# A change to a kernel

A Trainium2 kernel in Tile for eight cores. Each change is traced through the code before it is run; then its result is given, and at the end why.

## The inputs

From the reference program:

~~~python
D_MODEL = 2048
BATCH = 1
SEQ = 128
DEPTH = 1
DEC_BATCH = 1
DEC_SEQ = 512
PAST_LEN = 256
GRID_W = 64
HEAD_DIM = 128
ATTN_WIDTH = D_MODEL // 2
NA_HEADS = ATTN_WIDTH // HEAD_DIM
POOL_WIDTH = D_MODEL - ATTN_WIDTH
POOL_GROUPS = 4
POOL_GROUP_WIDTH = POOL_WIDTH // POOL_GROUPS
POOL_WINDOWS = (2, 4, 8, 16)
MIX_WIDTH = ATTN_WIDTH + POOL_WIDTH
IN_WIDTH = 3 * ATTN_WIDTH + POOL_WIDTH
WIN_R_MAX = 8
WIN_C = 16
STRIP_C = 2 * WIN_C
Q_BLOCK = 128
D_FF = ((8 * D_MODEL + 3 * 256 - 1) // (3 * 256)) * 256
EPS = 1e-6
NEG = -1e30
kernel_name = "hybrid_natten_poolmix_flow_step"
_drawn_inputs = setup_float32
def setup_float32(seed: int = 0) -> dict:
    key = jax.random.key(0)
    ks = jax.random.split(key, 24)
    f32 = jnp.float32
    def nrm(k, shape, scale):
        return jax.random.normal(k, shape, f32) * scale
    def gain(k, shape):
        return 1.0 + 0.05 * jax.random.normal(k, shape, f32)
    return {
        "x_prompt": nrm(ks[0], (BATCH, SEQ, D_MODEL), 1.0),
        "x_sample": nrm(ks[1], (DEC_BATCH, DEC_SEQ, D_MODEL), 1.0),
        "cache_k": nrm(ks[2], (DEC_BATCH, DEPTH, PAST_LEN, NA_HEADS, HEAD_DIM), 1.0),
        "cache_v": nrm(ks[3], (DEC_BATCH, DEPTH, PAST_LEN, NA_HEADS, HEAD_DIM), 1.0),
        "c": nrm(ks[4], (DEC_BATCH, D_MODEL), 1.0),
        "c_ctx": nrm(ks[5], (D_MODEL,), 1.0),
        "w_ada": nrm(ks[6], (DEPTH, D_MODEL, 6 * D_MODEL), 0.5 * D_MODEL ** -0.5),
        "b_ada": nrm(ks[7], (DEPTH, 6 * D_MODEL), 0.02),
        "norm1_g": gain(ks[8], (DEPTH, D_MODEL)),
        "w_in": nrm(ks[9], (DEPTH, D_MODEL, IN_WIDTH), D_MODEL ** -0.5),
        "q_norm_g": gain(ks[10], (DEPTH, HEAD_DIM)),
        "k_norm_g": gain(ks[11], (DEPTH, HEAD_DIM)),
        "rpb": nrm(ks[12], (DEPTH, NA_HEADS, 2 * WIN_R_MAX - 1, 2 * WIN_C - 1), 0.1),
        "w_pool": nrm(ks[13], (DEPTH, POOL_GROUPS, POOL_GROUP_WIDTH, POOL_GROUP_WIDTH), POOL_GROUP_WIDTH ** -0.5),
        "pool_scale": gain(ks[14], (DEPTH, POOL_WIDTH)),
        "out_norm_attn_g": gain(ks[15], (DEPTH, ATTN_WIDTH)),
        "out_norm_pool_g": gain(ks[16], (DEPTH, POOL_WIDTH)),
        "w_out": nrm(ks[17], (DEPTH, MIX_WIDTH, D_MODEL), MIX_WIDTH ** -0.5),
        "norm2_g": gain(ks[18], (DEPTH, D_MODEL)),
        "w_gate": nrm(ks[19], (DEPTH, D_MODEL, D_FF), D_MODEL ** -0.5),
        "w_up": nrm(ks[20], (DEPTH, D_MODEL, D_FF), D_MODEL ** -0.5),
        "w_down": nrm(ks[21], (DEPTH, D_FF, D_MODEL), D_FF ** -0.5),
    }
def setup_float32(seed=0):
    import zlib
    import numpy as np
    out = dict(_drawn_inputs(seed))
    spreads = {}
    factors = {'q_norm_g': 7.568,
     'rpb': 7.637,
     'pool_scale': 5.6,
     'out_norm_attn_g': 5.533,
     'out_norm_pool_g': 5.673,
     'norm2_g': 4.224}
    for name, (base, spread) in spreads.items():
        noise = np.random.default_rng([zlib.crc32(name.encode()), seed]).standard_normal(out[name].shape)
        drawn = base * np.exp(spread * noise) if base else spread * noise
        out[name] = __import__('jax').numpy.asarray(drawn.astype(out[name].dtype))
    for name, factor in factors.items():
        out[name] = (out[name] * factor).astype(out[name].dtype)
    return out
def setup_inputs():
    return {k: jnp.asarray(v).astype(jnp.bfloat16) for k, v in setup_float32(0).items()}
~~~

## The kernel

This version passes the check below.

~~~python
import numpy as np
import ml_dtypes
import concourse.bass as bass
import concourse.tile as tile
from concourse import mybir
BF = mybir.dt.bfloat16
F32 = mybir.dt.float32
AF = mybir.ActivationFunctionType
OP = mybir.AluOpType
AX = mybir.AxisListType
GROUPS = [list(range(8))]
EIGHT = ("core_a", "core_b", "hbm")
K = 1024
EPS = 1e-6
P2 = 48 * K
PH = 69 * K
P3 = 90 * K
P4 = 122 * K
P5 = 147 * K
KEYT = {0: [0, 1], 1: [0, 1, 2], 2: [1, 2, 3], 3: [2, 3]}
CHUNKS = ([4, 0, 1], [2, 3])
def input_shard_spec():
    return {
        "cache_k": (None, None, None, EIGHT, None),
        "cache_v": (None, None, None, EIGHT, None),
        "rpb": (None, EIGHT, None, None),
        "w_pool": (None, ("core_a", "core_b"), None, "hbm"),
        "pool_scale": (None, EIGHT),
        "out_norm_attn_g": (None, EIGHT),
        "out_norm_pool_g": (None, EIGHT),
        "w_out": (None, None, EIGHT),
        "norm2_g": (None, EIGHT),
        "w_gate": (None, None, EIGHT),
        "w_up": (None, None, EIGHT),
        "w_down": (None, None, EIGHT),
    }
def _bf(a):
    return np.ascontiguousarray(a).astype(ml_dtypes.bfloat16)
def _raw_pos():
    cb, r, c = np.meshgrid(np.arange(4), np.arange(8), np.arange(16), indexing="ij")
    return (r * 64 + cb * 16 + c).reshape(-1)
def _band(length, w):
    t = np.arange(length)
    lo = np.clip(t - w // 2, 0, length)
    hi = np.clip(t + w // 2, 0, length)
    m = np.zeros((length, length), np.float64)
    for i in range(length):
        m[lo[i]:hi[i], i] = 1.0 / (hi[i] - lo[i])
    return m - np.eye(length)
def _band_table():
    raw = _raw_pos()
    rows = []
    for core in range(8):
        w = (2, 4, 8, 16)[core // 2]
        s = _band(512, w)[np.ix_(raw, raw)].reshape(4, 128, 512)
        p = _band(128, w)
        rows.append(np.concatenate([s[0], s[1], s[2], s[3], p], axis=1))
    return _bf(np.stack(rows))
def _mask_tables():
    onehot = np.zeros((16, 128), np.float32)
    for q in range(128):
        onehot[q % 16, q] = 1.0
    mask = []
    for qb in range(4):
        for kt in KEYT[qb]:
            qc = qb * 16 + np.arange(16)[:, None]
            kc = kt * 16 + np.arange(16)[None, :]
            qs = np.clip(qc - 8, 0, 48)
            mask.append(np.where((kc >= qs) & (kc < qs + 16), 0.0, -1e30))
    return _bf(np.concatenate([onehot] + mask, axis=1))
def kernel(tc: tile.TileContext, ins: dict, outs: list) -> None:
    nc = tc.nc
    V, S, G, PE, SP = nc.vector, nc.scalar, nc.gpsimd, nc.tensor, nc.sync
    cc_np = np.zeros((128, 800), np.float32)
    cc_np[:, 0:128] = np.eye(128)
    cc_np[:, 128:256] = np.eye(128)[::-1]
    cc_np[0:16, 256:544] = _mask_tables().astype(np.float32)
    consts_np = _bf(cc_np)
    consts_np[:, 544:800] = np.ascontiguousarray(np.eye(128, dtype=np.float32)).view(ml_dtypes.bfloat16)
    consts = nc.inline_tensor(consts_np, name="c_all")
    band_c = nc.inline_tensor(_band_table(), name="c_band")
    zero_c = nc.inline_tensor(_bf(np.zeros((1, 512))), name="c_zero")
    rpb_pad = nc.dram_tensor("rpb_pad", [1, 512], BF)
    with (
        tc.sbuf_pool(name="arena", bufs=1) as ar,
        tc.sbuf_pool(name="keep", bufs=1) as kp,
        tc.psum_pool(name="psum", bufs=1) as pp,
    ):
        def at(off, shape, dt, name, bufs=1):
            return ar.tile(shape, dt, name=name, tag=name, offset=off, bufs=bufs)
        def small(shape, dt, name, bufs=1):
            return kp.tile(shape, dt, name=name, tag=name, bufs=bufs)
        def ps_big():
            return pp.tile([128, 1024], F32, name="ps_s", tag="s", bufs=2)
        def ps_po():
            return pp.tile([128, 512], F32, name="ps_po", tag="po", bufs=1)
        def ps_fill():
            return pp.tile([128, 512], F32, name="ps_fill", tag="fill", bufs=1)
        def ps_tp(shape=(128, 1024), dt=BF):
            return pp.tile(list(shape), dt, name="ps_tp", tag="tp", bufs=2)
        def gather(dst, src, stream):
            dst, src = dst.bitcast(F32), src.bitcast(F32)
            with tc.collective(replica_groups=GROUPS, shared_outs=[dst], sems=1, stream=stream) as cc:
                inc = cc.remote_dma_broadcast_einops(
                    dst, src, remote_sem=cc.sems[0], repeat="R p f -> S p R f")
                cc.wait_inc(cc.sems[0], inc, acquire=[dst])
                return cc.last_trigger
        S.preload_act_table_set("natural_log_exp_and_others")
        vecA = small([48, 128], BF, "vecA")
        SP.dma_start(vecA[0:16, :], ins["c"][:].rearrange("o (k p) -> (o k) p", p=128))
        SP.dma_start(vecA[16:32, :], ins["c_ctx"][:].rearrange("(k p) -> k p", p=128))
        cst = small([128, 800], BF, "cst")
        G.dma_start(cst[:], consts[:])
        ident = cst[:, 0:128]
        jrev = cst[:, 128:256]
        mk = cst[0:16, 256:544]
        identf = cst[:, 544:800].bitcast(F32)
        G.dma_start(vecA[32:48, :], ins["norm1_g"][:].rearrange("o (k p) -> (o k) p", p=128))
        pid = nc.partition_id()
        x80 = at(P4, [80, 2048], BF, "x80")
        SP.dma_start(x80[0:64, :], ins["x_sample"][0][bass.ds(pid * 64, 64), :])
        SP.dma_start(x80[64:80, :], ins["x_prompt"][0][bass.ds(pid * 16, 16), :])
        eps = small([128, 1], F32, "eps")
        V.memset(eps[:], EPS)
        onesf = small([128, 128], F32, "onesf")
        V.memset(onesf[:], 1.0)
        ones1 = small([128, 1], BF, "ones1")
        V.memset(ones1[:], 1.0)
        wada = ins["w_ada"][:].rearrange("o (k p) n -> (o p) k n", p=128)
        ada = {}
        def load_ada(j, parts=2):
            t = at(P3, [128, 16, 256], BF, "ada", bufs=4)
            ada[j] = t
            step = 16 // parts
            for h in range(parts):
                SP.dma_start(
                    t[:, h * step:(h + 1) * step, :],
                    wada[:, h * step:(h + 1) * step, bass.ds(pid * 256 + j * 2048, 256)],
                )
        load_ada(1)
        load_ada(0)
        rp = rpb_pad[:]
        S.dma_start(rp, zero_c[:])
        vecB = small([19, 128], BF, "vecB")
        G.dma_start(
            vecB[0:12, :],
            ins["b_ada"][:].rearrange("o (j r t p) -> (o j) r t p", j=6, r=8, t=2)[:, bass.ds(pid, 1), :, :],
        )
        G.dma_start(vecB[12:14, :], ins["norm2_g"][:].rearrange("o (t p) -> (o t) p", p=128))
        for i, n in enumerate(["out_norm_attn_g", "pool_scale", "out_norm_pool_g", "q_norm_g", "k_norm_g"]):
            G.dma_start(vecB[14 + i:15 + i, :], ins[n][:])
        winu = ins["w_in"][:].rearrange("o (k p) n -> (o p) k n", p=128)
        w_qkv = at(P2, [128, 16, 384], BF, "w_qkv")
        w_u = at(P2 + 12 * K, [128, 16, 256], BF, "w_u")
        winq = ins["w_in"][:].rearrange("o (k p) (j n) -> (o p) k j n", p=128, j=4)
        def load_qkv(h):
            for j in range(3):
                SP.dma_start(w_qkv[:, 4 * h:4 * h + 4, j * 128:(j + 1) * 128],
                             winq[:, 4 * h:4 * h + 4, j, bass.ds(pid * 128, 128)])
        def gate(ap):
            V.memset(ap, 0.0)
        load_qkv(0)
        SP.dma_start(rp[:, 16:16 + 465], ins["rpb"][:].rearrange("o h a b -> (o h) (a b)"))
        ptA = ps_tp((128, 48))
        PE.transpose(ptA[:, 0:32], vecA[0:32, :], cst[0:32, 0:32])
        cT = small([128, 48], F32, "cT")
        V.tensor_copy(cT[:, 0:32], ptA[:, 0:32])
        ce = small([128, 32], F32, "ce")
        V.tensor_scalar(ce[:], cT[:, 0:32], -80.0, None, OP.max)
        S.activation(ce[:], ce[:], AF.Exp, scale=-1.0)
        V.tensor_scalar(ce[:], ce[:], 1.0, None, OP.add)
        V.reciprocal(ce[:], ce[:])
        sc = small([128, 16, 2], BF, "sc")
        V.tensor_tensor(
            sc[:].rearrange("p k c -> p c k"),
            ce[:].rearrange("p (c k) -> p c k", c=2),
            cT[:, 0:32].rearrange("p (c k) -> p c k", c=2),
            OP.mult,
        )
        xn = at(P4 + 4 * K, [80, 2048], BF, "xn")
        r1 = small([80, 1], F32, "r1")
        S.activation(xn[:], x80[:], AF.Square, accum_out=r1[:])
        S.activation(r1[:], r1[:], AF.Ln, scale=1.0 / 2048, bias=eps[0:80, 0:1])
        S.activation(r1[:], r1[:], AF.Exp, scale=-0.5)
        V.tensor_scalar(xn[:], x80[:], r1[:, 0:1], None, OP.mult)
        payA = at(P4 + 8 * K, [128, 16, 48], BF, "payA")
        payB = at(P4 + 10 * K, [128, 16, 32], BF, "payB")
        for half in range(2):
            tp = ps_tp()
            for kk in range(8):
                k = half * 8 + kk
                PE.transpose(tp[:, kk * 80:(kk + 1) * 80], xn[:, k * 128:(k + 1) * 128], cst[0:80, 0:80])
            tv = tp[:, 0:640].rearrange("p (k f) -> p k f", f=80)
            ks = slice(half * 8, half * 8 + 8)
            V.tensor_copy(payA[:, ks, 0:32], tv[:, :, 0:32])
            S.activation(payA[:, ks, 32:48], tv[:, :, 64:80], AF.Copy)
            V.tensor_copy(payB[:, ks, :], tv[:, :, 32:64])
        hA = at(P4 + 11 * K, [128, 8, 768], BF, "hA")
        hB = at(P4, [128, 8, 512], BF, "hB")
        hM = at(PH, [128, 16, 640], BF, "hM")
        gather(hA[:], payA[:].rearrange("p k f -> p (k f)"), "xA")
        ptB = ps_tp((128, 68))
        PE.transpose(ptB[:, 0:19], vecB[:], cst[0:19, 0:19])
        PE.transpose(ptB[:, 20:68], vecA[:], cst[0:48, 0:48])
        vb = small([128, 19], F32, "vb")
        V.tensor_copy(vb[:], ptB[:, 0:19])
        V.tensor_copy(cT[:, 32:48], ptB[:, 52:68])
        qs = small([128, 1], F32, "qs")
        V.scalar_tensor_tensor(qs[:], vb[:, 17:18], 128.0 ** -0.5, vb[:, 18:19], OP.mult, OP.mult)
        psop = small([128, 1], F32, "psop")
        V.tensor_tensor(psop[:], vb[:, 15:16], vb[:, 16:17], OP.mult)
        adaS = small([128, 6, 2, 2], F32, "adaS")
        def ada_mm(j):
            for t in range(2):
                ps = ps_fill()
                for k in range(16):
                    PE.matmul(ps[:, 0:2], lhsT=ada[j][:, k, t * 128:(t + 1) * 128],
                              rhs=sc[:, k, :], start=k == 0, stop=k == 15)
                V.tensor_scalar(adaS[:, j, t, :], ps[:, 0:2], vb[:, 2 * j + t:2 * j + t + 1], None, OP.add)
        ada_mm(1)
        ada_mm(0)
        ev1 = small([128, 8, 8], F32, "ev1")
        gather(ev1[:], adaS[:, 0:2, :, :].rearrange("p j t c -> p (j t c)"), "e1")
        gather(hB[:], payB[:].rearrange("p k f -> p (k f)"), "xB")
        s1 = small([128, 2, 16], F32, "s1")
        for c in range(2):
            V.scalar_tensor_tensor(
                s1[:, c, :].rearrange("p (r t) -> p r t", t=2),
                ev1[:, :, 4 + c:8:2], 1.0,
                cT[:, 32:48].rearrange("p (r t) -> p r t", t=2), OP.add, OP.mult)
        gate(w_qkv[0:1, 4:16, 0:384:128])
        for h in range(1, 4):
            load_qkv(h)
        for h in range(2):
            SP.dma_start(
                w_u[:, 8 * h:8 * h + 8, :],
                winu[:, 8 * h:8 * h + 8, bass.ds((pid // 2) * 256 + 3072, 256)],
            )
        chunk = at(P5 + 27 * K, [128, 265], BF, "chunk")
        kgb = small([128, 128], BF, "kgb")
        kg_ap = ins["k_norm_g"][:]
        SP.dma_start(kgb[:], bass.AP(kg_ap.tensor, 0, [[0, 128], [1, 128]]))
        ck = at(P5 + 28 * K, [128, 2, 128], BF, "ck")
        SP.dma_start(ck[:], ins["cache_k"][:].rearrange("a b (t p) h d -> (a b p) t (h d)", p=128))
        cv = at(P5 + 28 * K + 512, [128, 2, 128], BF, "cv")
        SP.dma_start(cv[:], ins["cache_v"][:].rearrange("a b (t p) h d -> (a b p) t (h d)", p=128))
        SP.dma_start(chunk[:], bass.AP(rp.tensor, 0, [[31, 8], [1, 16], [1, 265]]))
        load_ada(2)
        load_ada(4)
        band = at(P5 + 8 * K, [128, 2176], BF, "band")
        SP.dma_start(band[:], band_c[:][bass.ds(pid, 1), :, :].rearrange("o p f -> (o p) f"))
        wp = small([128, 2, 128], BF, "wp")
        SP.dma_start(wp[:], ins["w_pool"][:].rearrange("a b (t p) e -> (a b p) t e", p=128))
        w_out = at(P5, [128, 16, 256], BF, "w_out")
        SP.dma_start(w_out[:], ins["w_out"][:].rearrange("o (k p) n -> (o p) k n", p=128))
        load_ada(3)
        xs = small([128, 5, 256], BF, "xs")
        xs_view = ins["x_sample"][0].rearrange("(r c) d -> r c d", c=64)
        for t in (4, 0, 1, 2, 3):
            if t == 4:
                SP.dma_start(xs[:, t, :], ins["x_prompt"][0][:, bass.ds(pid * 256, 256)])
            else:
                SP.dma_start(xs[:, t, :], xs_view[:, t * 16:(t + 1) * 16, bass.ds(pid * 256, 256)])
        hA4 = hA[:].rearrange("p r (k f) -> p r k f", f=48)
        hB4 = hB[:].rearrange("p r (k f) -> p r k f", f=32)
        def modulate(dst, src, k, cnd, eng):
            scl = s1[:, cnd, k:k + 1]
            sft = ev1[:, k // 2, (k % 2) * 2 + cnd:(k % 2) * 2 + cnd + 1]
            if eng is V:
                V.tensor_scalar(dst, src, scl, sft, OP.mult, OP.add)
            else:
                S.activation(dst, src, AF.Identity, scale=scl, bias=sft)
        def modulate_pair(src4, k, t0, eng):
            modulate(hM[:, k, t0 * 128:t0 * 128 + 256].rearrange("p (b r c) -> p b r c", b=2, c=16),
                     src4[:, :, k, 0:32].rearrange("p r (b c) -> p b r c", b=2), k, 0, eng)
        def hview(t, k):
            return hM[:, k, t * 128:(t + 1) * 128]
        qT = at(P5 + 20 * K, [128, 5, 128], BF, "qT")
        kT = at(P5 + 20 * K + 1280, [128, 5, 128], BF, "kT")
        vt = at(P5 + 20 * K + 2560, [128, 5, 128], BF, "vt")
        pay_p = small([128, 906], BF, "pay_p")
        def qkv_post(t, ps):
            junk = small([128, 128], BF, "junk", bufs=2)
            st = small([128, 2], F32, "st", bufs=2)
            S.activation(junk[:], ps[:, 0:128], AF.Square, accum_out=st[:, 0:1])
            S.activation(junk[:], ps[:, 128:256], AF.Square, accum_out=st[:, 1:2])
            S.activation(st[:], st[:], AF.Ln, scale=1.0 / 128, bias=eps[:, 0:1])
            S.activation(st[:], st[:], AF.Exp, scale=-0.5)
            qk = at(P5 + 24 * K, [128, 256], BF, "qk", bufs=2)
            V.tensor_scalar(qk[:, 0:128], ps[:, 0:128], st[:, 0:1], None, OP.mult)
            V.tensor_scalar(qk[:, 128:256], ps[:, 128:256], st[:, 1:2], None, OP.mult)
            S.activation(vt[:, t, :], ps[:, 256:384], AF.Copy)
            tp = ps_tp()
            PE.transpose(tp[:, 0:128], qk[:, 0:128], ident)
            PE.transpose(tp[:, 128:256], qk[:, 128:256], ident)
            V.tensor_copy(qT[:, t, :], tp[:, 0:128])
            V.tensor_scalar(kT[:, t, :], tp[:, 128:256], qs[:, 0:1], None, OP.mult)
            if t == 4:
                G.tensor_tensor(pay_p[:, 650:778], qk[:, 128:256], kgb[:], OP.mult)
                G.tensor_copy(pay_p[:, 778:906], vt[:, 4, :])
        pqs = ps_big()
        pq = {4: pqs[:, 0:512], 0: pqs[:, 512:1024], 1: ps_fill()}
        for k in range(16):
            modulate(hM[:, k, 512:640].rearrange("p (r c) -> p r c", c=16), hA4[:, :, k, 32:48], k, 1, S)
            modulate_pair(hA4, k, 0, V)
            for t in (4, 0, 1):
                PE.matmul(pq[t][:, 0:384], lhsT=hview(t, k), rhs=w_qkv[:, k, :], start=k == 0, stop=k == 15)
        for t in (4, 0, 1):
            qkv_post(t, pq[t])
        pqs = ps_big()
        pq = {2: pqs[:, 0:512], 3: pqs[:, 512:1024]}
        for k in range(16):
            modulate_pair(hB4, k, 2, V if k % 5 < 3 else S)
            for t in (2, 3):
                PE.matmul(pq[t][:, 0:384], lhsT=hview(t, k), rhs=w_qkv[:, k, :], start=k == 0, stop=k == 15)
        for t in (2, 3):
            qkv_post(t, pq[t])
        ckT = at(P5 + 29 * K, [128, 256], BF, "ckT")
        tpc = ps_tp()
        for i in range(2):
            PE.transpose(tpc[:, i * 128:(i + 1) * 128], ck[:, i, :], ident)
        V.tensor_scalar(ckT[:], tpc[:, 0:256], vb[:, 17:18], 128.0 ** -0.5, OP.mult, OP.mult)
        pay_a = [small([128, 390], BF, "pay_a0"), small([128, 260], BF, "pay_a1")]
        moff = {}
        o = 128
        for qb in range(4):
            moff[qb] = o
            o += 16 * len(KEYT[qb])
        def attention(t):
            ps = ps_big()
            if t == 4:
                nloc, n = 128, 128
                PE.matmul(ps[:, 0:128], lhsT=qT[:, 4, :], rhs=kT[:, 4, :], start=True, stop=True)
            else:
                kts = KEYT[t]
                nk = len(kts)
                nloc = nk * 128
                n = nloc + 256
                PE.matmul(ps[:, 0:nloc], lhsT=qT[:, t, :],
                          rhs=kT[:, kts[0]:kts[0] + nk, :], start=True, stop=False)
                b0 = 16 + (kts[0] - t) * 16
                c3 = chunk[:]
                bias_ap = bass.AP(c3.tensor, c3.offset + b0, [list(c3.ap[0]), [16, nk], [31, 8], [1, 16]])
                PE.matmul(ps[:, 0:nloc], lhsT=jrev, rhs=bias_ap, start=False, stop=False)
                m3 = mk
                mask_ap = bass.AP(m3.tensor, m3.offset + moff[t], [list(m3.ap[0]), [16, nk], [0, 8], [1, 16]])
                PE.matmul(ps[:, 0:nloc], lhsT=mk[:, 0:128], rhs=mask_ap, start=False, stop=True)
                if nk == 2:
                    PE.matmul(ps[:, nloc:nloc + 256], lhsT=qT[:, t, :], rhs=ckT[:], start=True, stop=True)
                else:
                    for i in range(2):
                        PE.matmul(ps[:, nloc + i * 128:nloc + (i + 1) * 128], lhsT=qT[:, t, :],
                                  rhs=ckT[:, i * 128:(i + 1) * 128], start=True, stop=True)
            nm = small([128, 2], F32, "nm", bufs=2)
            V.tensor_reduce(nm[:, 0:1], ps[:, 0:n], AX.X, OP.max, negate=True)
            p = at(P5 + 15 * K, [128, 640], BF, "p", bufs=2)
            S.activation(p[:, 0:n], ps[:, 0:n], AF.Exp, bias=nm[:, 0:1], accum_out=nm[:, 1:2])
            V.reciprocal(nm[:, 1:2], nm[:, 1:2])
            V.tensor_scalar(p[:, 0:n], p[:, 0:n], nm[:, 1:2], None, OP.mult)
            tp = ps_tp()
            nt = n // 128
            for i in range(nt):
                PE.transpose(tp[:, i * 128:(i + 1) * 128], p[:, i * 128:(i + 1) * 128], ident)
            pT = at(P5 + 17 * K + 512, [128, 640], BF, "pT", bufs=2)
            V.tensor_copy(pT[:, 0:n], tp[:, 0:n])
            po = ps_po()
            for i in range(nt):
                if i * 128 < nloc:
                    vv = vt[:, 4 if t == 4 else KEYT[t][i], :]
                else:
                    vv = cv[:, i - nloc // 128, :]
                PE.matmul(po[:, 0:128], lhsT=vv, rhs=pT[:, i * 128:(i + 1) * 128], start=i == 0, stop=i == nt - 1)
            ch = 0 if t in CHUNKS[0] else 1
            i = CHUNKS[ch].index(t)
            pay = pay_a[ch]
            S.activation(pay[:, i * 128:(i + 1) * 128], po[:, 0:128], AF.Copy, scale=vb[:, 14:15])
            sq = small([128, 128], BF, "sq", bufs=2)
            S.activation(sq[:], po[:, 0:128], AF.Square)
            pst = po[:, 256:512]
            PE.matmul(pst[:, 0:1], lhsT=sq[:], rhs=ones1[:], start=True, stop=True)
            so = len(CHUNKS[ch]) * 128 + 2 * i
            V.tensor_copy(pay[:, so:so + 2].bitcast(F32), pst[:, 0:1])
        eva = [at(P4 + 14 * K + 512, [128, 8, 390], BF, "eva0"), at(P4 + 20 * K + 768, [128, 8, 260], BF, "eva1")]
        evp = at(P4, [128, 8, 906], BF, "evp")
        for t in CHUNKS[0]:
            attention(t)
        gather(eva[0][:], pay_a[0][:], "e2a")
        for t in CHUNKS[1]:
            attention(t)
        gather(eva[1][:], pay_a[1][:], "e2b")
        ut = at(P5 + 12 * K + 512, [128, 5, 256], BF, "ut")
        for t in (4, 0, 1, 2, 3):
            ps = ps_fill()
            for k in range(16):
                PE.matmul(ps[:, 0:256], lhsT=hview(t, k), rhs=w_u[:, k, :], start=k == 0, stop=k == 15)
            S.activation(ut[:, t, :], ps[:, 0:256], AF.Copy)
        dT = at(PH, [128, 2, 640], BF, "dT")
        for c in range(2):
            ps = ps_big()
            for t in range(4):
                PE.matmul(ps[:, 0:512], lhsT=ut[:, t, c * 128:(c + 1) * 128],
                          rhs=band[:, t * 512:(t + 1) * 512], start=t == 0, stop=t == 3)
            PE.matmul(ps[:, 512:640], lhsT=ut[:, 4, c * 128:(c + 1) * 128], rhs=band[:, 2048:2176],
                      start=True, stop=True)
            V.tensor_copy(dT[:, c, :], ps[:, 0:640])
        ps = ps_big()
        for (a, b) in ((0, 512), (512, 640)):
            for c in range(2):
                PE.matmul(ps[:, a:b], lhsT=wp[:, c, :], rhs=dT[:, c, a:b], start=c == 0, stop=c == 1)
        sqp = at(P5 + 25 * K, [128, 640], BF, "sqp")
        S.activation(sqp[:], ps[:, 0:640], AF.Square, scale=vb[:, 15:16])
        V.tensor_scalar(pay_p[:, 0:640], ps[:, 0:640], psop[:, 0:1], None, OP.mult)
        pst = ps_fill()
        for t in range(5):
            PE.matmul(pst[:, t:t + 1], lhsT=sqp[:, t * 128:(t + 1) * 128], rhs=ones1[:], start=True, stop=True)
        V.tensor_copy(pay_p[:, 640:650].bitcast(F32), pst[:, 0:5])
        gather(evp[:], pay_p[:], "e2p")
        SP.dma_start(outs[2][0, 0].rearrange("t h d -> t (h d)"), evp[:, :, 650:778])
        SP.dma_start(outs[3][0, 0].rearrange("t h d -> t (h d)"), evp[:, :, 778:906])
        for j in (2, 4, 3):
            ada_mm(j)
        load_ada(5)
        ada_mm(5)
        rowg = small([128, 2, 2, 256], F32, "rowg")
        for gi, j in enumerate((2, 5)):
            for c in range(2):
                ps = ps_fill()
                for t in range(2):
                    dg = small([128, 128], F32, "dg", bufs=2)
                    V.tensor_scalar(dg[:], identf[:], adaS[:, j, t, c:c + 1], None, OP.mult)
                    PE.matmul(ps[:, t * 128:(t + 1) * 128], lhsT=onesf[:], rhs=dg[:], start=True, stop=True)
                S.activation(rowg[:, gi, c, :], ps[:, 0:256], AF.Copy)
        s2 = small([128, 2, 2], F32, "s2")
        for t in range(2):
            V.tensor_scalar(s2[:, t, :], adaS[:, 4, t, :], 1.0, vb[:, 12 + t:13 + t], OP.add, OP.mult)
        wg = at(0, [128, 16, 704], BF, "wg")
        wu = at(22 * K, [128, 16, 704], BF, "wu")
        gsrc = ins["w_gate"][:].rearrange("o (k p) n -> (o p) k n", p=128)
        usrc = ins["w_up"][:].rearrange("o (k p) n -> (o p) k n", p=128)
        for (a, b) in ((0, 256), (256, 512), (512, 704)):
            SP.dma_start(wg[:, :, a:b], gsrc[:, :, a:b])
            SP.dma_start(wu[:, :, a:b], usrc[:, :, a:b])
        wh = at(44 * K, [128, 16, 128], BF, "wh")
        G.tensor_copy(wh[:, :, 0:64], wg[:, :, 640:704])
        G.tensor_copy(wh[:, :, 64:128], wu[:, :, 640:704])
        wd = at(P3, [128, 8, 6, 256], BF, "wd")
        dsrc = ins["w_down"][:].rearrange("o (r f) n -> (o r) f n", r=8)
        for r in range(8):
            SP.dma_start(wd[:, r, 0:5, :], dsrc[r, 0:640, :].rearrange("(t p) n -> p t n", p=128))
        SP.dma_start(wd[0:64, :, 5, :], dsrc[:, 640:704, :].rearrange("r p n -> p r n"))
        x1 = small([128, 5, 256], F32, "x1")
        pay3 = [small([128, 778], BF, "pay3a"), small([128, 516], BF, "pay3b")]
        ev3 = [at(P2, [128, 8, 778], BF, "ev3a"), at(P2 + 12 * K + 512, [128, 8, 516], BF, "ev3b")]
        widths = (386, 256)
        for t in range(2):
            V.tensor_copy(pay3[0][:, t * 386 + 384:t * 386 + 386], adaS[:, 3, t, :])
        rP = small([128, 5], F32, "rP")
        V.tensor_reduce(rP[:], evp[:, :, 640:650].bitcast(F32).rearrange("p r t -> p t r"), AX.X, OP.add)
        S.activation(rP[:], rP[:], AF.Ln, scale=1.0 / 1024, bias=eps[:, 0:1])
        S.activation(rP[:], rP[:], AF.Exp, scale=-0.5)
        for ch, toks in enumerate(CHUNKS):
            nt = len(toks)
            W = widths[ch]
            rA = small([128, 3], F32, "rA", bufs=2)
            V.tensor_reduce(
                rA[:, 0:nt], eva[ch][:, :, nt * 128:nt * 130].bitcast(F32).rearrange("p r t -> p t r"),
                AX.X, OP.add)
            S.activation(rA[:, 0:nt], rA[:, 0:nt], AF.Ln, scale=1.0 / 1024, bias=eps[:, 0:1])
            S.activation(rA[:, 0:nt], rA[:, 0:nt], AF.Exp, scale=-0.5)
            ss2 = small([128, 3], F32, "ss2", bufs=2)
            for i, t in enumerate(toks):
                cnd = 1 if t == 4 else 0
                pa = ps_big()
                for r in range(8):
                    PE.matmul(pa[:, 0:256], lhsT=eva[ch][:, r, i * 128:(i + 1) * 128], rhs=w_out[:, r, :],
                              start=r == 0, stop=r == 7)
                for r in range(8):
                    PE.matmul(pa[:, 256:512], lhsT=evp[:, r, t * 128:(t + 1) * 128], rhs=w_out[:, 8 + r, :],
                              start=r == 0, stop=r == 7)
                ta = small([128, 256], F32, "ta", bufs=2)
                S.activation(ta[:], pa[:, 0:256], AF.Copy, scale=rA[:, i:i + 1])
                V.scalar_tensor_tensor(ta[:], pa[:, 256:512], rP[:, t:t + 1], ta[:], OP.mult, OP.add)
                V.tensor_tensor(ta[:], ta[:], rowg[:, 0, cnd, :], OP.mult)
                V.tensor_tensor(x1[:, t, :], ta[:], xs[:, t, :], OP.add)
                x1b = small([128, 256], BF, "x1b", bufs=2)
                S.activation(x1b[:], x1[:, t, :], AF.Copy)
                junk2 = small([128, 256], BF, "junk2", bufs=2)
                S.activation(junk2[:], x1[:, t, :], AF.Square, accum_out=ss2[:, i:i + 1])
                tp = ps_tp()
                for dt_ in range(2):
                    PE.transpose(tp[:, dt_ * 128:(dt_ + 1) * 128], x1b[:, dt_ * 128:(dt_ + 1) * 128], ident)
                for dt_ in range(2):
                    V.tensor_scalar(pay3[ch][:, dt_ * W + i * 128:dt_ * W + (i + 1) * 128],
                                    tp[:, dt_ * 128:(dt_ + 1) * 128], s2[:, dt_, cnd:cnd + 1], None, OP.mult)
            V.tensor_copy(pay3[ch][:, 2 * W:2 * W + 2 * nt].bitcast(F32), ss2[:, 0:nt])
            gather(ev3[ch][:], pay3[ch][:], "e3%d" % ch)
        aw = [at(P5 + 19 * K, [128, 6, 384], BF, "awA"), at(P5 + 24 * K, [128, 6, 256], BF, "awB")]
        arv = [
            [at(PH, [128, 8, 3, 384], BF, "arA0"), at(P5, [128, 8, 3, 384], BF, "arA1")],
            [at(P4, [128, 8, 3, 256], BF, "arB0"), at(P4 + 12 * K + 256, [128, 8, 3, 256], BF, "arB1")],
        ]
        bgu = small([128, 6, 2, 2], F32, "bgu")
        FT = ([0, 1, 2], [3, 4, 5])
        for ch, toks in enumerate(CHUNKS):
            nt = len(toks)
            W = widths[ch]
            n = nt * 128
            G.memset(aw[ch][64:128, 5, :], 0.0)
            r2 = small([128, 3], F32, "r2", bufs=2)
            V.tensor_reduce(
                r2[:, 0:nt], ev3[ch][:, :, 2 * W:2 * W + 2 * nt].bitcast(F32).rearrange("p r t -> p t r"),
                AX.X, OP.add)
            S.activation(r2[:, 0:nt], r2[:, 0:nt], AF.Ln, scale=1.0 / 2048, bias=eps[:, 0:1])
            S.activation(r2[:, 0:nt], r2[:, 0:nt], AF.Exp, scale=-0.5)
            pr = ps_po()
            for i in range(nt):
                dg = small([128, 128], F32, "dg", bufs=2)
                V.tensor_scalar(dg[:], identf[:], r2[:, i:i + 1], None, OP.mult)
                PE.matmul(pr[:, i * 128:(i + 1) * 128], lhsT=onesf[:], rhs=dg[:], start=True, stop=True)
            rb = at(P5 + 27 * K, [128, 384], F32, "rb", bufs=2)
            S.activation(rb[:, 0:n], pr[:, 0:n], AF.Copy)
            for grp in range(2):
                for slot, ft in enumerate(FT[grp]):
                    ps = ps_big()
                    m = 64 if ft == 5 else 128
                    if ft == 5:
                        for k in range(16):
                            PE.matmul(ps[:, 0:W], lhsT=wh[:, k, :],
                                      rhs=ev3[ch][:, k // 2, (k % 2) * W:(k % 2) * W + W],
                                      start=k == 0, stop=k == 15)
                        gp, up = ps[0:64, 0:512], ps[64:128, 0:512]
                        rbu = rb[64:128, :]
                    else:
                        for (wt, o2) in ((wg, 0), (wu, 512)):
                            for k in range(16):
                                PE.matmul(ps[:, o2:o2 + W], lhsT=wt[:, k, ft * 128:(ft + 1) * 128],
                                          rhs=ev3[ch][:, k // 2, (k % 2) * W:(k % 2) * W + W],
                                          start=k == 0, stop=k == 15)
                        gp, up = ps[:, 0:512], ps[:, 512:1024]
                        rbu = rb
                    if ch == 0:
                        V.tensor_copy(bgu[0:m, ft, 0, :], gp[:, 384:386])
                        V.tensor_copy(bgu[0:m, ft, 1, :], up[:, 384:386])
                    g1 = at(P3 + 24 * K, [128, 384], F32, "g1", bufs=2)
                    u1 = at(P3 + 27 * K, [128, 384], F32, "u1", bufs=2)
                    sg = at(P3 + 30 * K, [128, 384], BF, "sg", bufs=2)
                    V.tensor_tensor(g1[0:m, 0:n], gp[:, 0:n], rb[0:m, 0:n], OP.mult)
                    V.tensor_tensor(u1[0:m, 0:n], up[:, 0:n], rbu[:, 0:n], OP.mult)
                    spans = ((0, 128, 1), (128, 384, 0)) if ch == 0 else ((0, 256, 0),)
                    for (a, b, cnd) in spans:
                        S.activation(sg[0:m, a:b], g1[0:m, a:b], AF.Silu, bias=bgu[0:m, ft, 0, cnd:cnd + 1])
                        V.scalar_tensor_tensor(
                            aw[ch][0:m, ft, a:b],
                            u1[0:m, a:b], bgu[0:m, ft, 1, cnd:cnd + 1], sg[0:m, a:b], OP.add, OP.mult)
                dst = arv[ch][grp]
                gather(dst[:].rearrange("p r t f -> p r (t f)"),
                       aw[ch][:, 3 * grp:3 * grp + 3, :].rearrange("p t f -> p (t f)"), "e4%d%d" % (ch, grp))
        ys_view = outs[1][0].rearrange("(r c) d -> r c d", c=64)
        for ch, toks in enumerate(CHUNKS):
            for i, t in enumerate(toks):
                cnd = 1 if t == 4 else 0
                pd = ps_po() if i % 2 == 0 else ps_fill()
                j = 0
                for grp in range(2):
                    for slot, ft in enumerate(FT[grp]):
                        m = 64 if ft == 5 else 128
                        for r in range(8):
                            PE.matmul(pd[:, 0:256], lhsT=arv[ch][grp][0:m, r, slot, i * 128:(i + 1) * 128],
                                      rhs=wd[0:m, r, ft, :], start=j == 0, stop=j == 47)
                            j += 1
                ty = small([128, 256], F32, "ta", bufs=2)
                V.tensor_tensor(ty[:], pd[:, 0:256], rowg[:, 1, cnd, :], OP.mult)
                fo = small([128, 256], BF, "fo", bufs=2)
                V.tensor_tensor(fo[:], ty[:], x1[:, t, :], OP.add)
                fin = at((ch * 3 + i) * 4 * K, [128, 8, 256], BF, "fin%d" % t)
                gather(fin[:], fo[:], "e5%d" % t)
                if t == 4:
                    SP.dma_start(outs[0][0], fin[:].rearrange("p r f -> p (r f)"))
                else:
                    SP.dma_start(ys_view[:, t * 16:(t + 1) * 16, :], fin[:].rearrange("p r f -> p (r f)"))
~~~

## The check

Each version is built for the chip and then run in the instruction-level simulator with its race detector on. The run must end, and the outputs must be finite and agree with the reference within bounds. A version can fail by a data race, a semaphore race, a deadlock, NaN or inf, wrong values, a read of memory that it has not written, or a refusal by the build. The simulator fills memory that was never written with NaN and refuses most reads of bytes that still belong to an earlier tile. Tile gives a tile its slot at its first write; tiles of one tag take their slots in the order in which the code first writes them, while other ready work may be reordered; a deadlock over slots is found when the kernel is built. The race detector takes semaphore waits and drains, with what follows from them, as order. Queue order serves between TensorE's matmuls and transposes, except in the row-tile case below; on another engine it does not order a compute instruction's write after an earlier compute instruction's read, whatever the distance. It also counts as data races, when nothing orders them, two engines on one PSUM bank and 32-partition quadrant, reads included; two matmuls from different row tiles of one tiling mode into one bank and quadrant; and two Pool instructions in which different Q7 cores both read or both write the same 16 partitions, the cores being counted from each operand's start partition. A wait on an engine's compute instruction covers its earlier compute instructions. Most reads of SBUF or PSUM bytes last written under another tensor's name are refused, padding included.

## Change 1, to the kernel above

~~~diff
--- before.py
+++ after.py
@@ -107,8 +107,8 @@
                 return cc.last_trigger
         S.preload_act_table_set("natural_log_exp_and_others")
         vecA = small([48, 128], BF, "vecA")
-        SP.dma_start(vecA[0:16, :], ins["c"][:].rearrange("o (k p) -> (o k) p", p=128))
-        SP.dma_start(vecA[16:32, :], ins["c_ctx"][:].rearrange("(k p) -> k p", p=128))
+        S.dma_start(vecA[0:16, :], ins["c"][:].rearrange("o (k p) -> (o k) p", p=128))
+        S.dma_start(vecA[16:32, :], ins["c_ctx"][:].rearrange("(k p) -> k p", p=128))
         cst = small([128, 800], BF, "cst")
         G.dma_start(cst[:], consts[:])
         ident = cst[:, 0:128]
@@ -140,15 +140,16 @@
         load_ada(1)
         load_ada(0)
         rp = rpb_pad[:]
-        S.dma_start(rp, zero_c[:])
-        vecB = small([19, 128], BF, "vecB")
+        G.dma_start(rp, zero_c[:])
+        vecB = small([12, 128], BF, "vecB")
+        vecC = small([7, 128], BF, "vecC")
         G.dma_start(
             vecB[0:12, :],
             ins["b_ada"][:].rearrange("o (j r t p) -> (o j) r t p", j=6, r=8, t=2)[:, bass.ds(pid, 1), :, :],
         )
-        G.dma_start(vecB[12:14, :], ins["norm2_g"][:].rearrange("o (t p) -> (o t) p", p=128))
+        G.dma_start(vecC[0:2, :], ins["norm2_g"][:].rearrange("o (t p) -> (o t) p", p=128))
         for i, n in enumerate(["out_norm_attn_g", "pool_scale", "out_norm_pool_g", "q_norm_g", "k_norm_g"]):
-            G.dma_start(vecB[14 + i:15 + i, :], ins[n][:])
+            G.dma_start(vecC[2 + i:3 + i, :], ins[n][:])
         winu = ins["w_in"][:].rearrange("o (k p) n -> (o p) k n", p=128)
         w_qkv = at(P2, [128, 16, 384], BF, "w_qkv")
         w_u = at(P2 + 12 * K, [128, 16, 256], BF, "w_u")
@@ -157,8 +158,8 @@
             for j in range(3):
                 SP.dma_start(w_qkv[:, 4 * h:4 * h + 4, j * 128:(j + 1) * 128],
                              winq[:, 4 * h:4 * h + 4, j, bass.ds(pid * 128, 128)])
-        def gate(ap):
-            V.memset(ap, 0.0)
+        def gate(ap, src):
+            V.tensor_copy(ap, src.unsqueeze(2).to_broadcast(list(ap.shape)) if len(ap.shape) == 3 else src)
         load_qkv(0)
         SP.dma_start(rp[:, 16:16 + 465], ins["rpb"][:].rearrange("o h a b -> (o h) (a b)"))
         ptA = ps_tp((128, 48))
@@ -183,8 +184,9 @@
         S.activation(r1[:], r1[:], AF.Ln, scale=1.0 / 2048, bias=eps[0:80, 0:1])
         S.activation(r1[:], r1[:], AF.Exp, scale=-0.5)
         V.tensor_scalar(xn[:], x80[:], r1[:, 0:1], None, OP.mult)
-        payA = at(P4 + 8 * K, [128, 16, 48], BF, "payA")
-        payB = at(P4 + 10 * K, [128, 16, 32], BF, "payB")
+        payA = at(P4 + 10 * K + 768, [128, 16, 48], BF, "payA")
+        payB = at(P4 + 9 * K + 512, [128, 514], BF, "payB")
+        payBv = payB[:, 0:512].rearrange("p (k f) -> p k f", f=32)
         for half in range(2):
             tp = ps_tp()
             for kk in range(8):
@@ -194,41 +196,49 @@
             ks = slice(half * 8, half * 8 + 8)
             V.tensor_copy(payA[:, ks, 0:32], tv[:, :, 0:32])
             S.activation(payA[:, ks, 32:48], tv[:, :, 64:80], AF.Copy)
-            V.tensor_copy(payB[:, ks, :], tv[:, :, 32:64])
-        hA = at(P4 + 11 * K, [128, 8, 768], BF, "hA")
-        hB = at(P4, [128, 8, 512], BF, "hB")
+            V.tensor_copy(payBv[:, ks, :], tv[:, :, 32:64])
+        hA = at(P4 + 12 * K + 512, [128, 8, 768], BF, "hA")
+        hB = at(P4, [128, 8, 514], BF, "hB")
         hM = at(PH, [128, 16, 640], BF, "hM")
         gather(hA[:], payA[:].rearrange("p k f -> p (k f)"), "xA")
-        ptB = ps_tp((128, 68))
-        PE.transpose(ptB[:, 0:19], vecB[:], cst[0:19, 0:19])
-        PE.transpose(ptB[:, 20:68], vecA[:], cst[0:48, 0:48])
+        ptB = ps_tp((128, 64))
+        PE.transpose(ptB[:, 0:12], vecB[:], cst[0:12, 0:12])
+        PE.transpose(ptB[:, 16:64], vecA[:], cst[0:48, 0:48])
         vb = small([128, 19], F32, "vb")
-        V.tensor_copy(vb[:], ptB[:, 0:19])
-        V.tensor_copy(cT[:, 32:48], ptB[:, 52:68])
+        V.tensor_copy(vb[:, 0:12], ptB[:, 0:12])
+        V.tensor_copy(cT[:, 32:48], ptB[:, 48:64])
+        adaS = small([128, 6, 2, 2], F32, "adaS")
+        def ada_mm(*js):
+            ps = ps_fill()
+            for j in js:
+                for t in range(2):
+                    for k in range(16):
+                        PE.matmul(ps[:, 4 * j + 2 * t:4 * j + 2 * t + 2], lhsT=ada[j][:, k, t * 128:(t + 1) * 128],
+                                  rhs=sc[:, k, :], start=k == 0, stop=k == 15)
+            a, n = min(js), len(js)
+            V.tensor_tensor(
+                adaS[:, a:a + n, :, :].rearrange("p j t c -> p (j t) c"),
+                ps[:, 4 * a:4 * (a + n)].rearrange("p (q c) -> p q c", c=2),
+                vb[:, 2 * a:2 * (a + n)].unsqueeze(2).to_broadcast([128, 2 * n, 2]), OP.add)
+        ada_mm(1, 0)
+        ev1 = small([128, 8, 8], F32, "ev1")
+        gather(ev1[:], adaS[:, 0:2, :, :].rearrange("p j t c -> p (j t c)"), "e1")
+        V.tensor_copy(payB[:, 512:514], ev1[:, 0, 0:2])
+        gather(hB[:], payB[:], "xB")
+        ptC = ps_tp((128, 8))
+        PE.transpose(ptC[:, 0:7], vecC[:], cst[0:7, 0:7])
+        V.tensor_copy(vb[:, 12:19], ptC[:, 0:7])
         qs = small([128, 1], F32, "qs")
         V.scalar_tensor_tensor(qs[:], vb[:, 17:18], 128.0 ** -0.5, vb[:, 18:19], OP.mult, OP.mult)
         psop = small([128, 1], F32, "psop")
         V.tensor_tensor(psop[:], vb[:, 15:16], vb[:, 16:17], OP.mult)
-        adaS = small([128, 6, 2, 2], F32, "adaS")
-        def ada_mm(j):
-            for t in range(2):
-                ps = ps_fill()
-                for k in range(16):
-                    PE.matmul(ps[:, 0:2], lhsT=ada[j][:, k, t * 128:(t + 1) * 128],
-                              rhs=sc[:, k, :], start=k == 0, stop=k == 15)
-                V.tensor_scalar(adaS[:, j, t, :], ps[:, 0:2], vb[:, 2 * j + t:2 * j + t + 1], None, OP.add)
-        ada_mm(1)
-        ada_mm(0)
-        ev1 = small([128, 8, 8], F32, "ev1")
-        gather(ev1[:], adaS[:, 0:2, :, :].rearrange("p j t c -> p (j t c)"), "e1")
-        gather(hB[:], payB[:].rearrange("p k f -> p (k f)"), "xB")
         s1 = small([128, 2, 16], F32, "s1")
         for c in range(2):
             V.scalar_tensor_tensor(
                 s1[:, c, :].rearrange("p (r t) -> p r t", t=2),
                 ev1[:, :, 4 + c:8:2], 1.0,
                 cT[:, 32:48].rearrange("p (r t) -> p r t", t=2), OP.add, OP.mult)
-        gate(w_qkv[0:1, 4:16, 0:384:128])
+        gate(w_qkv[0:1, 4:16, 0:384:128], adaS[0:1, 0, 0, 0:1])
         for h in range(1, 4):
             load_qkv(h)
         for h in range(2):
@@ -262,7 +272,7 @@
             else:
                 SP.dma_start(xs[:, t, :], xs_view[:, t * 16:(t + 1) * 16, bass.ds(pid * 256, 256)])
         hA4 = hA[:].rearrange("p r (k f) -> p r k f", f=48)
-        hB4 = hB[:].rearrange("p r (k f) -> p r k f", f=32)
+        hB4 = hB[:, :, 0:512].rearrange("p r (k f) -> p r k f", f=32)
         def modulate(dst, src, k, cnd, eng):
             scl = s1[:, cnd, k:k + 1]
             sft = ev1[:, k // 2, (k % 2) * 2 + cnd:(k % 2) * 2 + cnd + 1]
~~~

### Trace

1. The hunks in the diff's order:
 - Loads of `c` and `c_ctx` into `vecA[0:32]` move from the SP queue to the ACT queue.
 - The zero fill of `rpb_pad` moves from ACT to Pool. `vecB` shrinks to 12 rows. New `vecC`, 7 rows, takes `norm2_g` and the five gain rows.
 - `gate` becomes a `V.tensor_copy` from a source operand, in place of a memset.
 - `payA` moves to P4+10K+768. `payB` moves to P4+9K+512 and becomes `[128, 514]`, with view `payBv`.
 - `hA` moves to P4+12K+512. `hB` grows to `[128, 8, 514]`.
 - `ptB` becomes 64 columns wide, new `ptC` has 8 (tag `tp`), and `vb` is filled in two parts.
 - `ada_mm(*js)` packs its groups into one `fill` bank with one `V.tensor_tensor`. `payB[:, 512:514]` is copied from `ev1`, and the gather `xB` follows. `qs` and `psop` move after `ptC`.
 - `gate` is called with `adaS[0:1, 0, 0, 0:1]`. `hB4` slices columns 0:512.

2. Moved loads. `vecA` rows 0:16 and 16:32 come from ACT, rows 32:48 from Pool. The three ranges are disjoint. The first transpose reads `vecA[0:32, :]`, the second all 48 rows, and both follow these writes in program order, so Tile derives the waits. These are plain bf16 copies with no transpose, legal on HWDGE.

3. Does the DRAM buffer `rpb_pad` still have its order? `G.dma_start(rp, zero_c[:])` writes elements 0:512; then `SP.dma_start(rp[:, 16:16 + 465], ...)` overwrites 16:481, and `chunk` reads it through `rp.tensor`. Writer and overwriter sat on different queues before (ACT, SP) and still do (Pool, SP). The Trainium skill's DMA page says a queue orders nothing here and the completion semaphore does. Tile tracks write after write from access history, so the SP DMA waits for the Pool DMA whatever engine issued it. `chunk` on SP likewise waits for the second write. This closes.

4. Row mapping of `vecB` and `vecC`. `vecB[0:12]` is written whole by one DMA, six j values by two t. `vecC[0:2]` is `norm2_g`; i=0 writes row 2, i=2 row 4, i=4 row 6. All seven rows are written. After `V.tensor_copy(vb[:, 12:19], ptC[:, 0:7])`, norm2 sits in 12:14, attention gain in 14, `pool_scale` 15, pool gain 16, q gain 17, k gain 18. These are the indices of `qs` (17, 18), `psop` (15, 16), `ckT` (17), `attention` (14) and `s2` (12+t).

5. Transposes. `ptB[:, 0:12]` has an even count from byte 0; `ptB[:, 16:64]` starts at byte 32 with 48 columns. Rows 32:48 of `vecA` land in columns 16+32=48 to 64, which is what `V.tensor_copy(cT[:, 32:48], ptB[:, 48:64])` reads. Could the odd count of `ptC` harm a neighbour? The PSUM page says that an odd count of 2-byte elements zeroes the half-word after the last; that is column 7, inside the 8-wide tile and never read. Both `ptB` transposes start at SBUF row 0, so no second row position shares the bank. Columns 12:16 are not read.

6. `tp` slots (2). First writes go ptA, half 0, half 1, ptB, ptC, then the `qkv_post` tiles. `ptC` takes the slot of half 1, whose readers are the copies into `payA` and `payBv`; none waits on anything after `ptC`. Its data needs only Pool DMAs. No cycle forms.

7. `ada_mm(1, 0)`. First trip j=1, t=0: columns 4:6, k=0 start, k=15 stop. Then t=1: 6:8; j=0: 0:2 and 2:4. Does each `start` spoil an earlier group in the same bank? The PSUM page states that `first_mm` clears bits, not data, and that trouble comes from two groups open at once. Here each group finishes its 16 matmuls before the next starts, so its sums stay readable. Vector reads `ps[:, 0:8]` after all 64 matmuls.
 With a=0, n=2: output is `[128, 4, 2]`, PSUM input `[128, 4, 2]`, bias `vb[:, 0:4]` broadcast to `[128, 4, 2]`. Index q = 2j+t in all three, matching the former `vb[:, 2 * j + t]`. There is one PSUM input and one SBUF input, as the page requires. The later single calls, for example j=5, use columns 20:24, `adaS[:, 5]` and `vb[:, 10:12]`. `vb[:, 0:12]` is written before the first call.

8. Arena placement, offsets in bytes from P4:
 - `x80` 0 to 4096, `xn` to 8192.
 - `hB` 8·514·2 = 8224, so 0 to 8224.
 - `payB` 9728 + 1028 = 10756.
 - `payA` 11008 + 1536 = 12544.
 - `hA` 12800 + 12288 = 25088; P5 − P4 = 25600.
 Rounded to 32 bytes, `payB` ends at 10784, below 11008. Of these, only `hB` overlaps `x80` and `xn`. Their last readers are the normalisation and the transposes, before the gather; the overlap is declared by offset and existed before. Later `eva`, `evp` and `arB` tiles overlap the moved tiles after their final reads, with release dependencies.

9. Space. `vecB` still costs 256 bytes per partition, since fewer partitions do not shrink it; `vecC` adds 256. The arena reaches P5+30K = 177K = 181248 bytes through `rb`. The keep pool summed with 32-byte rounding: the constants, vectors and small statistics up to `s1` 3744; `kgb`, `wp`, `xs`, `pay_p` 5152, giving 8896; `junk`, `st`, `pay_a`, `nm`, `sq` 2496, giving 11392; `rowg`, `dg`, `s2`, `x1` 10272, giving 21664; `pay3` 2624, giving 24288; `rP`, `rA`, `ss2`, `ta`, `x1b`, `junk2` 4256, giving 28544; `bgu`, `r2`, `fo` 1184, giving 29728. With `vecC` it is 29984, total 211232 against about 212992. It fits by about 1.7 KiB.

10. The dependency of `xB` on `e1`. `payB[:, 0:512]` is written by the two halves; `V.tensor_copy(payB[:, 512:514], ev1[:, 0, 0:2])` fills the last two, so all 514 are written under that name. `ev1` is read after `cc.wait_inc(..., acquire=[dst])`. Can a cycle of cores arise? `e1` on any core needs `adaS`, hence `ada[1]`, `ada[0]`, `sc` and `vb[:, 0:12]`, all local; nothing needs `hB`. Every core therefore sends `e1`, receives all eight, then sends `xB`. Bitcast to F32, the payload is 257 columns and the destination `[128, 8, 257]`, both consistent with the einops.
 `hB4` drops columns 512:514, so the extra values never reach the arithmetic.

11. `gate`. The destination is `[1, 12, 3]`; the source `[1, 1]` becomes `[1, 1, 1]` and is broadcast to `[1, 12, 3]` with zero steps, from F32 SBUF to bf16 SBUF on Vector. The written elements are k 4 to 15, columns 0, 128, 256 of partition 0. Does any survive into the matmuls? `load_qkv(1)` covers k 4:8, `load_qkv(3)` 12:16, each with all three 128-column blocks, so every one is overwritten, after a tracked wait. `load_qkv(0)` touches k 0:4 only. SP issued `load_ada(1)` and `load_ada(0)` earlier, so the gate's source does not wait on the loads it holds back.

12. Weighing. No step found a fault. The riskiest new access is the tail of `payB` read by the `xB` broadcast; `V.tensor_copy(payB[:, 512:514], ev1[:, 0, 0:2])` writes it after the `e1` acquire. The next risks are the tight space and the double broadcast in `gate`, which have consistent sums and shapes. The forecast is that the version passes.

Verdict before the run: it passes the check (chance of passing: 85 in 100).

### Result

The version passed the check.

## Why change 1 passed

A near version deadlocked:

~~~text
concourse.bass_interp.DeadlockException: Deadlock detected!
Tile hA_191 (needed by I-195, InstRemoteDMABroadcastHostgenTriggerAnt from kernel.py::103) is waiting for a slot of tag 'hA' (without tag= or offset=, a tile's tag is its name) of pool 'arena' (bufs=1); live tiles on the bytes of that tag's free slots: payA_165.
Tile ev3a_1031 (needed by I-1139, InstRemoteDMABroadcastHostgenTriggerAnt from kernel.py::103) is waiting for a slot of tag 'ev3a' (without tag= or offset=, a tile's tag is its name) of pool 'arena' (bufs=1); live tiles on the bytes of that tag's free slots: w_qkv_142, w_u_143.
[cut]
~~~

From that version to this one:

~~~diff
--- before.py
+++ after.py
@@ -198,5 +198,5 @@
             S.activation(payA[:, ks, 32:48], tv[:, :, 64:80], AF.Copy)
             V.tensor_copy(payBv[:, ks, :], tv[:, :, 32:64])
-        hA = at(P4 + 12 * K, [128, 8, 768], BF, "hA")
+        hA = at(P4 + 12 * K + 512, [128, 8, 768], BF, "hA")
         hB = at(P4, [128, 8, 514], BF, "hB")
         hM = at(PH, [128, 16, 640], BF, "hM")
~~~

The near version broke in the arena around `payA`. Change 1 moves it to P4+10K+768, byte 11008 from P4. At 16·48·2 = 1536 bytes it ends at 12544. The broadcast of stream "xA" reads `payA` and writes `hA`, so both tiles must be live in one instruction. `hA = at(P4 + 12 * K + 512, ...)` starts at 12800, 256 bytes past that end, and finishes at 25088, below P5 at 25600.

In the near version `hA` starts at 12288, so its first 256 bytes lie on `payA`. Its first write needs the slot; the slot is free only after `payA` is released; the release waits for the broadcast of the same gather to read `payA`, and that broadcast also writes `hA`. The message names this pair: `hA_191` waits on bytes where `payA_165` is live. The rule comes from the message and from the stated slot rule, that a tile takes its slot at its first write. The second line, `ev3a_1031` against `w_qkv_142` and `w_u_143`, is likely a consequence: the work that reads those weights needs `hA`.

The other moved pair also holds: `hB` ends at 8224 and `payB`, its source, starts at 9728. The near version was refused at build, so nothing reached a chip; the passing version on a chip is not run.

The trace in hindsight. The forecast was right. Step 8 decided it: it put `payA` at 11008 to 12544 and `hA` at 12800 to 25088, so source and destination of one broadcast are disjoint. It did not say that an overlap there would deadlock the build, and step 12 named the tail of `payB` as the riskiest access instead. The result settles the fit in space of step 9 (211232 bytes of about 208 KiB), the legality of the double broadcast in `gate` of step 11, and the slot order of step 6, for this build and the simulator.

To carry over. When a change moves or widens arena tiles at fixed offsets, add up the bytes of the source and destination of each gather: if they overlap, the destination waits for a slot that only its own gather's broadcast can free.
